# A change to a kernel

A Trainium2 kernel in raw Bass. Each change is traced through the code before it is run; then its result is given, and at the end why.

## The inputs

From the reference program:

~~~python
D_MODEL = 1024
BATCH = 1
SEQ = 1024
DEPTH = 2
DEC_BATCH = 8
DEC_SEQ = 4
PAST_LEN = 4096
PAGE_SIZE = 128
EPS = 1e-6
POOL_GROUPS = 4
POOL_GC = 64
POOL_W = POOL_GROUPS * POOL_GC
POOL_WINDOWS = (2, 4, 8, 16)
POOL_BUF = 15
MLA_H = 8
Q_LORA = 256
KV_LORA = 128
NOPE = 64
ROPE_DIM = 32
V_DIM = 64
MLA_W = MLA_H * V_DIM
ROPE_BASE = 10000.0
MLA_SCALE = (NOPE + ROPE_DIM) ** -0.5
Q_BLOCK = 128
GLA_H = 4
GLA_DK = 32
GLA_DV = 64
GLA_W = GLA_H * GLA_DV
GATE_RANK = 16
GATE_TAU = 16.0
GLA_CHUNK = 64
IN_WIDTHS = (POOL_W, Q_LORA, KV_LORA, ROPE_DIM, GLA_H * GLA_DK, GLA_H * GLA_DK, GLA_W, GATE_RANK, GLA_W)
IN_SPLITS = tuple(int(s) for s in np.cumsum(IN_WIDTHS)[:-1])
P_IN = sum(IN_WIDTHS)
MIX_W = POOL_W + MLA_W + GLA_W
N_MEM = 256
X_H = 4
X_HD = 128
X_W = X_H * X_HD
N_GROUPS = 4
EXP_PER_GROUP = 8
N_EXPERTS = N_GROUPS * EXP_PER_GROUP
TOP_K = 2
D_EXPERT = 256
MOE_BLOCK = 128
kernel_name = 'hybrid_pool_mla_gla_hiermoe_step'
~~~

The reference program's inputs, by name, type and shape:

~~~text
x_prompt: float32 [1, 1024, 1024]
x_sample: float32 [8, 4, 1024]
mem_prompt: float32 [1, 256, 1024]
cache_ckv: float32 [2, 320, 128, 128]
cache_kpe: float32 [2, 320, 128, 32]
page_table: int32 [8, 32]
state_pool: float32 [2, 8, 15, 256]
state_gla: float32 [2, 8, 4, 32, 64]
cache_mem_k: float32 [2, 8, 256, 4, 128]
cache_mem_v: float32 [2, 8, 256, 4, 128]
g_mix: float32 [2, 1024]
w_in: float32 [2, 1024, 1456]
w_pool: float32 [2, 4, 64, 64]
pool_scale: float32 [2, 256]
g_qn: float32 [2, 256]
w_uq: float32 [2, 256, 768]
g_kvn: float32 [2, 128]
w_uk: float32 [2, 128, 8, 64]
w_uv: float32 [2, 128, 8, 64]
w_gk2: float32 [2, 16, 128]
b_gk: float32 [2, 128]
g_gla: float32 [2, 64]
w_out: float32 [2, 1024, 1024]
g_x: float32 [2, 1024]
g_mem: float32 [2, 1024]
w_xq: float32 [2, 1024, 512]
w_xk: float32 [2, 1024, 512]
w_xv: float32 [2, 1024, 512]
w_xo: float32 [2, 512, 1024]
g_ffn: float32 [2, 1024]
w_rg: float32 [2, 1024, 4]
b_rg: float32 [2, 4]
w_re: float32 [2, 1024, 32]
b_re: float32 [2, 32]
w_eg: float32 [2, 32, 1024, 256]
w_eu: float32 [2, 32, 1024, 256]
w_ed: float32 [2, 32, 256, 1024]
g_final: float32 [1024]
~~~

## The kernel

This version passes the check below. Parts that the changes do not touch are left out, as marked.

~~~python
from contextlib import ExitStack
import numpy as np
import concourse.bass as bass
from concourse import mybir
F32 = mybir.dt.float32
I32 = mybir.dt.int32
U8 = mybir.dt.uint8
ALU = mybir.AluOpType
ACT = mybir.ActivationFunctionType
AX = mybir.AxisListType.X
P = 128
DEPTH, D, SEQ, DB, DT = 2, 1024, 1024, 8, 4
KT = D // P
ND = DB * DT
TOK = SEQ + ND
NCH = 3
CH = TOK // NCH
NT = SEQ // P
EPS = 1e-6
H, NOPE, ROPE, VD = 8, 64, 32, 64
QK = NOPE + ROPE
MLA_SCALE = float(QK) ** -0.5
GH, GK, GV = 4, 32, 64
# ... lines 24 to 30 left out
BLK = PAST // P
# ... lines 32 to 42 left out
NSLOT = 3
# ... lines 44 to 56 left out
def turn_slots():
    at = {}
    for p in FIRST:
        at[0, p] = len(at)
    for i in range(PAIRS):
        for s, qb in enumerate(ORDER):
            for e in range(2):
                for half in range(1 + qb // 4):
                    at[i, s, e, half] = len(at)
            if s == 0 and i >= 1:
                at[i - 1, "scale", 0] = len(at)
            if s == NT - 1:
                at[i, "scale", 1] = len(at)
            if i + 1 < PAIRS:
                for p in AHEAD[s]:
                    at[i + 1, p] = len(at)
    at[PAIRS - 1, "scale", 0] = len(at)
    return at
SLOT = turn_slots()
BARRIERS = (2, 3, 4, 5, 9)
BY_DVE = tuple(range(0, NT + 1, 2))
BY_POOL = tuple(t for t in range(NT + 1) if t not in BY_DVE)
X_ORDER = (0, 1, 2, NT) + tuple(range(3, NT))
_c = {}
_at = 0
for _n, _w in (("ident", 128), ("ones", 128), ("causal", 128), ("below", 128), ("headmask", GH), ("bdmask", GW),
               ("newmask", DB * ND), ("rowbatch", DB), ("colbatch", DB * ND), ("pool_inv", 2), ("pool_fix", 32),
               ("iota32", 32), ("steps128", 8), ("pmod", 1), ("over", OVER), ("sel", ND)):
    _c[_n] = (_at, _w)
    _at += _w
NCONST = _at
_v = {}
_at = 0
for _n, _w in (("g_mix", 8), ("g_x", 8), ("g_ffn", 8), ("g_mem", 8), ("g_qn", 2), ("g_kvn", 1), ("b_gk", 1),
               ("pool_scale", 2), ("g_gla", 1), ("g_next", 8)):
    _v[_n] = (_at, _w)
    _at += _w
NVEC = _at
def constants():
    c = np.zeros((P, NCONST), np.float32)
    def put(name, a):
        at, w = _c[name]
        c[:, at:at + w] = np.asarray(a, np.float32).reshape(-1, w) if np.ndim(a) == 2 else a
    i = np.arange(P)
    put("ident", np.eye(P))
# ... lines 102 to 132 left out
def build(nc, ins, outs):
    with ExitStack() as ctx:
# ... lines 135 to 137 left out
        def sem(name):
            s = ctx.enter_context(nc.semaphore(name))
            sems.append(s)
            return s
# ... lines 142 to 156 left out
        ps = ctx.enter_context(nc.psum_tensor("ps", [P, 8, 512], F32))
# ... lines 158 to 165 left out
        MIX, XN, PR, VG = 0, W, 2 * W, 3 * W
        SC = 3 * W + (NT + 1) * 512
        def con(name, rows=P):
            at, w = _c[name]
            return consts[0:rows, at:at + w]
        def gain(name, k=0, rows=P):
            at, _ = _v[name]
            return vec[0:rows, at + k:at + k + 1]
        ident, ones = con("ident"), con("ones")
# ... lines 175 to 194 left out
        qpe_dec = view(SC + 1792, DB, 4, ND)
# ... lines 196 to 224 left out
        ck = [view(XN + j * 5120, BLK, P) for j in range(NSLOT)]
        kr_c = [view(XN + j * 5120 + 4096, BLK, ROPE) for j in range(NSLOT)]
        HB = BLK // 2
        ct, k4 = view(XN + NSLOT * 5120, 2, HB, P), view(XN + NSLOT * 5120 + 4096, 2, 512)
        pd, pdt = view(XN + NSLOT * 5120 + 5120, 2 * 512), view(S2, 2, 512)
# ... lines 230 to 255 left out
        both = view(R + 1764, NT + 2, NE)
# ... lines 257 to 289 left out
        z_done, z_evac, gate_e = sem("z_done"), sem("z_evac"), sem("gate_e")
        pooled, pool_mm, pool_evac = sem("pooled"), sem("pool_mm"), sem("pool_evac")
        vv_done, vv_evac, wuv_full = sem("vv_done"), sem("vv_evac"), sem("wuv_full")
        utr_done, utr_evac, states_stored = sem("utr_done"), sem("utr_evac"), sem("states_stored")
        w_full = [sem(f"w_full{j}") for j in range(2)]
        s_done, nmax_ready, p_ready = sem("s_done"), sem("nmax_ready"), sem("p_ready")
        tp_done = sem("tp_done")
        tp_free = [sem(f"tp_free{j}") for j in range(2)]
        qswap_full = [[sem(f"qswap_high{e}"), sem(f"qswap_low{e}")] for e in range(2)]
        q_rope, rec_ready = sem("q_rope"), sem("rec_ready")
        y_free = sem("y_free")
        g_sub, g_exp, g_pool, g_dve = sem("g_sub"), sem("g_exp"), sem("g_pool"), sem("g_dve")
        at_done, at_free = sem("at_done"), sem("at_free")
        kt_done, kt_evac, st_done, st_ready = sem("kt_done"), sem("kt_evac"), sem("st_done"), sem("st_ready")
        o_done, o_evac, o_root, o_norm = sem("o_done"), sem("o_evac"), sem("o_root"), sem("o_norm")
        ot_done, ot_evac, ds_full = sem("ot_done"), sem("ot_evac"), sem("ds_full")
        dkt_ready = sem("dkt_ready")
        g_zero = sem("g_zero")
        turned, k4_done, k4_evac = sem("turned"), sem("k4_done"), sem("k4_evac")
        turn_free = [sem("turn_free_act"), sem("turn_free_dve")]
        sc_done, m_ready, pd_ready, pv_done, o_kept = sem("sc_done"), sem("m_ready"), sem("pd_ready"), sem("pv_done"), sem("o_kept")
        tail_pe, tail_dve = sem("tail_pe"), sem("tail_dve")
        ck_full = [sem(f"ck_full{j}") for j in range(NSLOT)]
        mem_full, wxv_full, sq_added, mssq_ready = sem("mem_full"), sem("wxv_full"), sem("sq_added"), sem("mssq_ready")
        mstd_ready, mnorm_ready, mv_done, mv_evac = sem("mstd_ready"), sem("mnorm_ready"), sem("mv_done"), sem("mv_evac")
        qm_ready = sem("qm_ready")
        xs_done, xm_ready, xp_ready = sem("xs_done"), sem("xm_ready"), sem("xp_ready")
        xt_done, xt_evac, xv_done = sem("xt_done"), sem("xt_evac"), sem("xv_done")
        xon_ready, xot_done, xot_evac = sem("xon_ready"), sem("xot_done"), sem("xot_evac")
        kd_full, vd_full = sem("kd_full"), sem("vd_full")
        wr_full, lg_done, lg_evac, lt_done = sem("wr_full"), sem("lg_done"), sem("lg_evac"), sem("lt_done")
        rx_in, rx_out = sem("rx_in"), sem("rx_out")
        both_ready, ranked, routed = sem("both_ready"), sem("ranked"), sem("routed")
        xr_done, xr_evac, xg_ready = sem("xr_done"), sem("xr_evac"), sem("xg_ready")
        hot_ready, tabled, idx_ready = sem("hot_ready"), sem("tabled"), sem("idx_ready")
        row_moved = [sem(f"row_moved{j}") for j in range(4)]
        we_full, xb_full, y_sent = [sem(f"we_full{j}") for j in range(4)], [sem(f"xb_full{j}") for j in range(2)], [sem(f"y_sent{j}") for j in range(2)]
# ... lines 327 to 333 left out
        def combined(t):
            return (c_ready, BY_DVE.index(t) + 1) if t in BY_DVE else (c_pool, BY_POOL.index(t) + 1)
# ... lines 336 to 364 left out
        chunks = [(c, slice(c * CH, (c + 1) * CH)) for c in range(NCH)]
        block = ctx.enter_context(nc.Block())
        @block.sync
        def _(sp):
# ... lines 369 to 381 left out
            with sp.Fori(0, DEPTH) as l:
# ... lines 383 to 428 left out
                for i in range(PAIRS):
                    for e in range(2):
                        if i >= 1:
                            sp.wait_ge(q_rope, 4 * i - 3 + e)
                        swap_load(2 * i + e, 0, (1, 2), slice(512, TOK))
                    if i == 0:
                        pair_load(1)
                    for e in range(2):
                        if i >= 1:
                            sp.wait_ge(q_rope, 4 * i - 1 + e)
                        swap_load(2 * i + e, 1, (0,), slice(0, 512))
# ... lines 440 to 518 left out
        def _(pe):
            pe.wait_ge(setup, 48)
            def token_sums(c):
                pe.wait_ge(sq_ready, c + 1)
                if c == 2:
                    pe.wait_ge(std_ready, 1)
                for k in range(KT):
                    mm = pe.matmul(ps[:, 6 + c % 2, 0:CH], ones, sq[:, k, chunks[c][1]], start=k == 0, stop=k == KT - 1)
                mm.then_inc(ssq_ready, 1)
            for c in range(NCH):
                token_sums(c)
            with pe.Fori(0, DEPTH) as l:
# ... lines 531 to 537 left out
                def linear(groups, first, use, src, units=8, per=1, normed=None):
# ... lines 539 to 545 left out
                    def body(i):
                        for j in range(RING * per):
                            n = first + RING * per * i + j
# ... lines 549 to 578 left out
                for k in range(2):
                    pe.transpose(ps[0:POOL_BUF, 6, k * P:(k + 1) * P], pr[:, k, SEQ - POOL_BUF:SEQ], ident)
                for k in range(2):
                    mm = pe.transpose(ps[0:ND, 7, k * P:(k + 1) * P], pr[:, k, SEQ:TOK], ident)
# ... lines 583 to 626 left out
                def project(i, piece):
# ... lines 628 to 630 left out
                    tok = (slice(0, 512), slice(512, 1024), slice(SEQ, TOK))[c]
# ... lines 632 to 661 left out
                def transposes(i, s, e):
                    qb = ORDER[s]
                    pe.wait_ge(p_ready, 16 * i + 2 * s + e + 1)
                    for half in range(1 + qb // 4):
                        m = SLOT[i, s, e, half]
                        bank = slot_free(m)
                        for kb in range(4 * half, min(4 * half + 4, qb + 1)):
                            mm = pe.transpose(ps[:, bank, (kb % 4) * P:(kb % 4 + 1) * P], prob[:, e, kb * P:(kb + 1) * P], ident)
# ... lines 670 to 685 left out
                def scale(i, hf):
# ... lines 687 to 689 left out
                    for qb in range(4):
                        for e in range(2):
                            mm = pe.matmul(ps[64 * e:64 * e + 64, bank, qb * P:(qb + 1) * P],
                                           row_rec[:, i % 2, e, 4 * hf + qb:4 * hf + qb + 1].broadcast_to([P, 64]), ident,
# ... lines 694 to 726 left out
                def levels(n):
# ... lines 728 to 733 left out
                    for lv in range(NL):
                        for h in range(GH):
                            r = slice(GK * h, GK * (h + 1))
                            pe.matmul(ps[:, h, lv * HALF:(lv + 1) * HALF], g_k[r, p, lv, :], g_q[r, p, lv, :], start=True, stop=True)
                    pe.matmul(ps[:, 5, 0:GH], g_qk[:, p, :], con("headmask"), start=True, stop=True).then_inc(at_done, 1)
                def turn_kt(n):
                    pe.wait_ge(g_pool, 2 * n + 2)
                    pe.wait_ge(st_ready, n + 1)
                    pe.transpose(ps[:, 7, 0:P], g_kt[:, n % 2, :], ident).then_inc(kt_done, 1)
                def outputs(n):
# ... lines 744 to 746 left out
                    pe.matmul(ps[:, 4, 0:GW], g_qe[:, n % 2, :], state, start=True, stop=False, skip_group_check=True)
                    for h in range(GH):
                        mm = pe.matmul(ps[:, 4, h * GV:(h + 1) * GV], g_att[:, n % 2, h, :], vg[:, n, h * GV:(h + 1) * GV],
                                       start=False, stop=h == GH - 1, skip_group_check=True)
# ... lines 751 to 754 left out
                def turn_o(n):
# ... lines 756 to 758 left out
                    for k in range(2):
                        at = GW * (n % 2) + k * P
                        mm = pe.transpose(ps[:, 6, at:at + P], g_o[:, n % 4, k * P:(k + 1) * P], ident)
# ... lines 762 to 780 left out
                pe.transpose(ps[0:ND, 7, 0:P], g_kt[:, 0, 0:ND], ident).then_inc(kt_done, 1)
                pe.wait_ge(ds_full, 16 * GH)
                pe.wait_ge(at_free, NT + 1)
                for b in range(DB):
                    pe.matmul(ps[0:ND, 4, 0:GW], d_qe[:, b, :], d_state[:, b, :], start=b == 0, stop=False, skip_group_check=True)
                for h in range(GH):
                    mm = pe.matmul(ps[0:ND, 4, h * GV:(h + 1) * GV], g_att[0:ND, 0, h, 0:ND], vg[0:ND, NT, h * GV:(h + 1) * GV],
                                   start=False, stop=h == GH - 1, skip_group_check=True)
# ... lines 789 to 791 left out
                    if b >= 2:
                        pe.wait_ge(st_ready, NT + 1 + b - 1)
                    pe.matmul(ps[:, 7 - 2 * (b % 2), 0:GW], d_kt[0:ND, b, :], vg[0:ND, NT, 0:GW],
                              start=True, stop=True).then_inc(st_done, 1)
                pe.wait_ge(o_norm, NT + 1)
                pe.wait_ge(ot_evac, NT)
                for k in range(2):
                    mm = pe.transpose(ps[:, 6, k * ND:(k + 1) * ND], g_o[0:ND, 0, k * P:(k + 1) * P], ident[0:ND, 0:ND])
                mm.then_inc(ot_done, 1)
                stage_end(pe, 3)
                pe.wait_ge(tail_dve, 1)
                pe.transpose(ps[:, 3, 0:P], ckv_rep.rearrange("p r k -> p (r k)"), ident).then_inc(tail_pe, 1)
                for n in range(DB):
                    out = ps[0:ND, 7, n * ND:(n + 1) * ND]
                    pe.matmul(out, q_dec[:, n, :], ckv_new, start=True, stop=False)
                    mm = pe.matmul(out, qpe_new[64:96, n, :], kr_new[64:96, :], start=False, stop=True)
                mm.then_inc(tail_pe, 1)
                def ring_turns(u, blocks):
                    if u >= 2:
                        pe.wait_ge(turn_free[u % 2], u // 2)
                    for j, b in enumerate(blocks):
                        mm = pe.transpose(ps[:, u % 2, j * P:(j + 1) * P], b, ident)
                    mm.then_inc(turned, 1)
                def turn_half(n, h, u):
                    s = n % NSLOT
                    for g in range(4):
                        ring_turns(u + g, [ck[s][:, HB * h + 4 * g + j, :] for j in range(4)])
                    if 2 * n + h >= 1:
                        pe.wait_ge(k4_evac, 2 * n + h)
                    for g in range(4):
                        mm = pe.transpose(ps[:, 2, g * P:(g + 1) * P],
                                          kr_c[s][:, HB * h + 4 * g:HB * h + 4 * g + 4, :].rearrange("p j r -> p (j r)"), ident)
                    mm.then_inc(k4_done, 1)
                def turn_probs(n, u):
                    pe.wait_ge(pd_ready, n + 2)
                    for g in range(2):
                        ring_turns(u + g, [pd[:, (4 * g + j) * P:(4 * g + j + 1) * P] for j in range(4)])
                def latent_scores(n, h, first):
                    bank = 4 + 2 * (n % 2) + h
                    for j in range(4):
                        mm = pe.matmul(ps[ND * j:ND * (j + 1), bank, :].rearrange("p (g k) -> p g k", g=4), q_dec[:, n, :],
                                       ct[:, h].rearrange("p (g j) k -> p g j k", j=4)[:, :, j, :],
                                       start=first, stop=not first, skip_group_check=True)
                    return mm
                def rope_scores(n, h, first):
                    return pe.matmul(ps[:, 4 + 2 * (n % 2) + h, :], qpe_dec[:, n, :, :].rearrange("p j q -> p (j q)"), k4[:, h, :],
                                     start=first, stop=not first, skip_group_check=True)
                def half_ready(n, h, u):
                    pe.wait_ge(turn_free[0], (u + 4) // 2)
                    pe.wait_ge(turn_free[1], (u + 4) // 2)
                    pe.wait_ge(k4_evac, 2 * n + h + 1)
                def values(n, u):
                    pe.wait_ge(turn_free[0], (u + 2) // 2)
                    pe.wait_ge(turn_free[1], (u + 2) // 2)
                    if n >= 1:
                        pe.wait_ge(o_kept, n)
                    for g in range(8):
                        for j in range(4):
                            mm = pe.matmul(ps[ND * j:ND * (j + 1), 3, 0:P],
                                           pdt[:, g // 4, (g % 4) * P + ND * j:(g % 4) * P + ND * (j + 1)],
                                           ck[n % NSLOT][:, 4 * g + j, :], start=g == 0, stop=g == 7, skip_group_check=True)
                    mm.then_inc(pv_done, 1)
                u = 0
                for n in range(DB):
                    pe.wait_ge(ck_full[n % NSLOT], 32 * (n // NSLOT + 1))
# ... lines 857 to 861 left out
                        turn_probs(n - 1, up)
                        u += 2
                    u1 = u
                    turn_half(n, 1, u1)
                    u = u1 + 4
                    half_ready(n, 0, u0)
                    rope_scores(n, 0, True)
                    latent_scores(n, 0, False)
                    if n == 1:
                        pe.wait_ge(tail_dve, 3)
                    if n >= 1:
                        values(n - 1, up)
                    half_ready(n, 1, u1)
                    latent_scores(n, 1, True)
                    rope_scores(n, 1, False).then_inc(sc_done, 1)
                pe.wait_ge(pd_ready, DB + 1)
                pe.wait_ge(tail_dve, 4)
                pe.wait_ge(k4_evac, 2 * DB)
                pe.transpose(ps[0:DB, 2, 0:P], m_all, ident)
                pe.transpose(ps[0:DB, 2, P:P + ND], m_new[0:ND, :], ident[0:ND, 0:ND])
                pe.transpose(ps[0:DB, 2, 160:160 + P], l_all, ident)
                pe.transpose(ps[0:DB, 2, 160 + P:320], l_new[0:ND, :], ident[0:ND, 0:ND]).then_inc(tail_pe, 1)
                turn_probs(DB - 1, u)
                values(DB - 1, u)
                pe.wait_ge(tail_dve, 6)
                pe.transpose(ps[:, 2, 0:DB], st_e[0:DB, 0:4, :].rearrange("p j q -> p (j q)"), ident[0:DB, 0:DB])
                pe.transpose(ps[0:ND, 2, DB:2 * DB], st_e[0:DB, 4, :], ident[0:DB, 0:DB]).then_inc(tail_pe, 1)
                pe.wait_ge(tail_dve, 7)
                for g in range(2):
                    mm = pe.transpose(ps[:, 2, 64 + g * ND:64 + (g + 1) * ND], pn_w[0:ND, 4 * g:4 * g + 4, :].rearrange("p b k -> p (b k)"),
                                      ident[0:ND, 0:ND])
                mm.then_inc(tail_pe, 1)
                pe.wait_ge(tail_dve, 8)
                pe.wait_ge(o_kept, DB)
                for n in range(DB):
                    r = slice(ND * (n % 4), ND * (n % 4) + ND)
# ... lines 898 to 902 left out
                for h in range(H):
                    mm = pe.matmul(ps[64 * (h % 2):64 * (h % 2) + 64, 5, (h // 2) * ND:(h // 2 + 1) * ND],
                                   wuv[:, h * VD:(h + 1) * VD], o_lat[:, h].rearrange("p b t -> p (b t)"),
                                   start=True, stop=True, skip_group_check=True)
# ... lines 907 to 931 left out
                def x_scores(i):
# ... lines 933 to 939 left out
                    else:
                        pe.wait_ge(qm_ready, XH)
                        pe.wait_ge(kd_full, 16 * DB)
                        for b in range(DB):
                            for h in range(XH):
                                mm = pe.matmul(ps[ND * h:ND * (h + 1), 2 * p, 0:NMEM], d_qm[:, h, b, :], kd[b][:, h, :],
                                               start=b == 0, stop=b == DB - 1, skip_group_check=True)
                    mm.then_inc(xs_done, 1)
                def x_turn(i):
                    p, t = i % 2, X_ORDER[i]
                    pe.wait_ge(xp_ready, i + 1)
                    for g in range(2):
                        if i >= 1:
                            pe.wait_ge(xt_evac, 2 * i - 1 + g)
                        for h in range(XH if t < NT else 1):
                            mm = pe.transpose(ps[:, 4 + g, h * P:(h + 1) * P], px[:, p, h, g * P:(g + 1) * P], ident)
                        mm.then_inc(xt_done, 1)
                def x_values(i):
# ... lines 958 to 968 left out
                    else:
                        pe.wait_ge(vd_full, 16 * DB)
                        for b in range(DB):
                            for g in range(2):
                                for h in range(XH):
                                    mm = pe.matmul(ps[ND * h:ND * (h + 1), 6, 0:P], d_pt[:, g, h, b, :], vd[b][:, g, h * P:(h + 1) * P],
                                                   start=b + g == 0, stop=b == DB - 1 and g == 1, skip_group_check=True)
                    mm.then_inc(xv_done, 1)
                def x_back(i):
# ... lines 978 to 981 left out
                    for h in range(XH if t < NT else 1):
                        mm = pe.transpose(ps[:, 7, h * P:(h + 1) * P], xon[:, p, h, :], ident)
# ... lines 984 to 1007 left out
                def logits(k):
# ... lines 1009 to 1011 left out
                    for c, tok in chunks:
                        mm = pe.matmul(lg_at[c], w_r[:, k, :], xn[:, k, tok], start=k == 0, stop=k == KT - 1, skip_group_check=True)
# ... lines 1014 to 1029 left out
                for t in range(NT + 1):
                    mm = pe.transpose(ps[:, 3, t * NR:(t + 1) * NR], lgt[0:NR, t * P:(t + 1) * P], ident[0:NR, 0:NR])
                mm.then_inc(lt_done, 1)
                def rows_of(t):
# ... lines 1034 to 1036 left out
                    for k in range(KT):
                        b = (k // 4) + (0 if t % 2 == 0 else 6)
                        mm = pe.transpose(ps[0:m, b, (k % 4) * P:(k % 4 + 1) * P], xn[:, k, t * P:t * P + m], ident)
# ... lines 1040 to 1056 left out
                def turn_x(n, p, full):
                    pe.wait_ge(xb_full[p], full)
                    pe.wait_ge(tx_evac, n)
                    for k in range(KT):
                        mm = pe.transpose(ps[:, k // 4, (k % 4) * P:(k % 4 + 1) * P], xb[:, p, k * P:(k + 1) * P], ident)
# ... lines 1062 to 1068 left out
                def turn_h(n):
                    pe.wait_ge(h_ready, n + 1)
                    pe.wait_ge(ht_evac, n)
                    for k in range(2):
                        mm = pe.transpose(ps[:, 6, k * P:(k + 1) * P], h_b[:, k * P:(k + 1) * P], ident)
# ... lines 1074 to 1103 left out
                            with pe.If(n_over > 4 * i + j):
                                n = NE + 4 * i + j
                                turn_x(n, j % 2, 16 * (NE // 2 + 2 * i + j // 2 + 1))
                                gate_up(n, j % 2, j, 16 * (NE // 4 + i + 1))
                                turn_h(n)
                                down(n, j % 2, j)
                end_layer(pe, l)
                pe.sem_inc(turn, 1)
                for t in range(NT + 1):
                    m = P if t < NT else ND
                    if t >= 2:
                        pe.wait_ge(c_added, t - 1)
                    pe.wait_ge(*combined(t))
                    for k in range(KT):
                        mm = pe.transpose(ps[:, 2 * (t % 2) + k // 4, (k % 4) * m:(k % 4 + 1) * m], comb[0:m, t % 3, k * P:(k + 1) * P],
                                          ident[0:m, 0:m])
                    mm.then_inc(c_done, 1)
                    if t == 5:
                        token_sums(0)
                    if t == NT - 1:
                        token_sums(1)
                token_sums(2)
                pe.wait_ge(c_added, NT + 1)
        @block.scalar
        def _(act):
            step = Steps(act, act_step)
            act.wait_ge(setup, 48)
            def token_squares(tok):
                return act.activation(sq[:, :, tok], x[:, :, tok], ACT.Square, scale=D ** -0.5)
            def token_root(c):
                act.wait_ge(ssq_ready, c + 1)
                act.activation(rstd_n[:, chunks[c][1]], ps[:, 6 + c % 2, 0:CH], ACT.Sqrt, bias=EPS).then_inc(std_ready, 1)
            act.sem_inc(lin_evac, 2)
            for c, tok in chunks:
                act.wait_ge(x_moved[c], loaded[c])
                token_squares(tok).then_inc(sq_ready, 1)
            for c in range(NCH):
                token_root(c)
            with act.Fori(0, DEPTH) as l:
                def squares_of(n, dst, k):
                    act.wait_ge(lin_evac, n + 1 + 2)
                    act.activation(dst[:, k, :], x[:, k, :], ACT.Square, scale=D ** -0.5).then_inc(sq_ready, 1)
# ... lines 1146 to 1150 left out
                for j in range(IN_MT):
# ... lines 1152 to 1154 left out
                    act.activation(pr[:, j, :].rearrange("p (c n) -> p c n", c=NCH), ps[:, (j % 2) * NCH:(j % 2 + 1) * NCH, 0:CH],
                                   ACT.Copy, scale=DSZ if j == 6 else 1.0).then_inc(lin_evac, 1)
# ... lines 1157 to 1165 left out
                act.activation(u_out[0:POOL_BUF, 0, :], ps[0:POOL_BUF, 6, 0:GW], ACT.Copy).then_inc(utr_evac, 1)
                act.activation(u_out[0:ND, 1, :], ps[0:ND, 7, 0:GW], ACT.Copy).then_inc(utr_evac, 1)
                for t in range(NT + 1):
                    m = P if t < NT else ND
                    act.wait_ge(vg_done, t + 1)
                    if t < NT:
                        act.activation(silu[:, t, :], ps[:, 6 + t % 2, GW:512], ACT.Exp, scale=-1.0).then_inc(gate_e, 1)
                        act.activation(vg[:, t, :], ps[:, 6 + t % 2, :], ACT.Copy).then_inc(vg_evac, 1)
                    else:
# ... lines 1175 to 1177 left out
                        for g in range(4):
                            last = act.activation(vg[0:ND, t, P * g:P * (g + 1)], new[g], ACT.Copy)
# ... lines 1180 to 1191 left out
                    if t == 5:
                        act.wait_ge(pool_mm, 1)
                        for k in range(2):
                            act.activation(mix[:, k, :].rearrange("p (c n) -> p c n", c=NCH), ps[:, k * NCH:(k + 1) * NCH, 0:CH],
                                           ACT.Copy, scale=gain("pool_scale", k)).then_inc(pool_evac, 1)
                step.sync()
                step.restart()
                def keep_values(t):
                    act.wait_ge(vv_done, t + 1)
                    act.activation(vv[t // 4][:, t % 4, :], ps[:, 6 + t % 2, :], ACT.Copy).then_inc(vv_evac, 1)
                def evacuate(i, s, e):
                    qb = ORDER[s]
                    for half in range(1 + qb // 4):
# ... lines 1205 to 1207 left out
                        act.activation(pt[:, e, 512 * half:512 * half + w], ps[:, 4 + m % 2, 0:w], ACT.Copy).then_inc(tp_free[m % 2], 1)
# ... lines 1209 to 1214 left out
                def keep_scale(i, hf):
# ... lines 1216 to 1218 left out
                    act.activation(row_scale, ps[:, 4 + m % 2, :], ACT.Copy).then_inc(tp_free[m % 2], 1)
# ... lines 1220 to 1254 left out
                def take_kt(n, w):
                    act.wait_ge(kt_done, n + 1)
                    act.activation(g_ktt[0:w, n % 2, :], ps[0:w, 7, 0:P], ACT.Copy).then_inc(kt_evac, 1)
                def head_squares(n, w):
                    act.wait_ge(o_evac, n + 1)
                    for h in range(GH):
                        c = slice(h * GV, (h + 1) * GV)
# ... lines 1262 to 1265 left out
                def take_ot(n, w, cols):
                    act.wait_ge(ot_done, min(n + 2 - n % 2, NT + 1))
                    at = GW * (n % 2)
                    act.activation(mix[:, 6:8, cols], ps[:, 6, at:at + 2 * w].rearrange("p (k t) -> p k t", k=2), ACT.Copy,
# ... lines 1270 to 1273 left out
                for n in range(NT):
# ... lines 1275 to 1282 left out
                    if n >= 2 and n % 2 == 0:
                        for m in (n - 2, n - 1):
                            take_ot(m, P, slice(P * m, P * (m + 1)))
# ... lines 1286 to 1289 left out
                act.activation(g_last[:, 0, :], g_b[:, 0, 0:ND].rearrange("p (b t) -> p b t", b=DB)[:, :, DT - 1], ACT.Exp).then_inc(g_exp, 1)
                for m in (NT - 2, NT - 1):
                    take_ot(m, P, slice(P * m, P * (m + 1)))
                take_kt(NT, ND)
                head_squares(NT, ND)
                roots_of(ND, 1)
                take_ot(NT, ND, slice(SEQ, TOK))
                act.wait_ge(st_ready, NT + DB + 1)
                for h in range(GH):
                    rows, cols = slice(GK * h, GK * (h + 1)), slice(GV * h, GV * (h + 1))
                    act.dma_start(outs["gla_p"][bass.ds(l, 1), h].rearrange("a k v -> (a k) v"), state[rows, cols]).then_inc(states_stored, 16)
                    act.dma_start(outs["gla_s"][bass.ds(l, 1), :, h].rearrange("a b k v -> (a k) b v"), d_state[rows, :, cols]).then_inc(states_stored, 16)
                act.wait_ge(states_stored, 16 * (DB + 4 + 2 * GH))
                step.sync()
                step.restart()
                stage_end(act, 3)
                def take_turn(u, dst):
                    act.wait_ge(turned, u + 1)
                    act.activation(dst, ps[:, 0, :], ACT.Copy).then_inc(turn_free[0], 1)
                def probs(n):
                    act.wait_ge(m_ready, n + 1)
                    act.activation(pd, ps[:, 4 + 2 * (n % 2):6 + 2 * (n % 2), :].rearrange("p a n -> p (a n)"), ACT.Exp,
                                   bias=m_neg[:, n:n + 1], scale=MLA_SCALE, accum_out=l_all[:, n:n + 1]).then_inc(pd_ready, 1)
                act.wait_ge(tail_dve, 3)
                act.activation(p_new[0:ND], p_new[0:ND], ACT.Exp, scale=MLA_SCALE).then_inc(pd_ready, 1)
                u = 0
                for n in range(DB):
                    for h in range(2):
                        take_turn(u, ct[:, h, 0:4, :].rearrange("p b k -> p (b k)"))
                        if h == 0 and n >= 1:
                            probs(n - 1)
                        take_turn(u + 2, ct[:, h, 8:12, :].rearrange("p b k -> p (b k)"))
                        u += 4
                        if h == 0 and n >= 1:
                            take_turn(u, pdt[:, 0, :])
                            u += 2
                    act.wait_ge(k4_done, 2 * n + 2)
                    act.activation(k4[:, 1, :], ps[:, 2, :], ACT.Copy).then_inc(k4_evac, 1)
                probs(DB - 1)
                take_turn(u, pdt[:, 0, :])
                act.wait_ge(tail_dve, 5)
                act.activation(st_e[0:DB], st_d[0:DB], ACT.Exp, scale=MLA_SCALE).then_inc(pd_ready, 1)
                act.wait_ge(tail_pe, 7)
                act.activation(mix[:, 2:6, SEQ:TOK], ps[:, 5, 0:4 * ND].rearrange("p (k t) -> p k t", k=4), ACT.Copy).then_inc(act_step, 1)
                step.n += 1
                step.sync()
                step.restart()
                stage_end(act, 4)
                act.wait_ge(mem_full, 16)
                act.activation(mem_sq, mem, ACT.Square, scale=D ** -0.5).then_inc(sq_ready, 1)
                for k in range(KT):
                    if k == RING:
                        act.wait_ge(mssq_ready, 1)
                        act.activation(mem_r, ps[:, 6, 0:NMEM], ACT.Sqrt, bias=EPS).then_inc(mstd_ready, 1)
                    squares_of(IN_MT + k, sq, k)
                stage_end(act, 5)
                roots(ps, rstd[:, 0, :], CH, NCH, NCH, ssq_ready, std_ready)
                for j in range(XK_MT):
                    act.wait_ge(lin_done, IN_MT + OUT_MT + j + 1)
                    act.activation(mk[:, j, :], ps[:, (j % 2) * NCH, 0:NMEM], ACT.Copy).then_inc(lin_evac, 1)
                for t in range(2):
                    act.wait_ge(mv_done, t + 1)
                    act.activation(mv[:, t, :], ps[:, 6 + t, :], ACT.Copy).then_inc(mv_evac, 1)
# ... lines 1353 to 1363 left out
                def keep_pt(i):
                    for g in range(2):
                        act.wait_ge(xt_done, 2 * i + g + 1)
                        act.activation(pxt[:, i % 2, g, :], ps[:, 4 + g, :], ACT.Copy).then_inc(xt_evac, 1)
# ... lines 1368 to 1375 left out
                for k in range(KT):
                    act.wait_ge(lin_evac, IN_MT + OUT_MT + XK_MT + XQ_MT + k + 1 + 2)
                    act.activation(xn[:, k, :], x[:, k, :], ACT.Copy, scale=gain("g_ffn", k)).then_inc(xg_ready, 1)
                    act.activation(xsum if k == 0 else xsq[:, k % 2, :], x[:, k, :], ACT.Square, scale=D ** -0.5).then_inc(sq_ready, 1)
                for c, tok in chunks:
                    act.wait_ge(lg_done, c + 1)
                    act.activation(lgt[0:NR, tok], lg_at[c], ACT.Copy).then_inc(lg_evac, 1)
# ... lines 1383 to 1386 left out
                for t in range(NT + 1):
# ... lines 1388 to 1392 left out
                    act.activation(xr[0:m, t % 4, :].rearrange("p (a n) -> p a n", a=2), ps[0:m, b:b + 2, :], ACT.Copy,
# ... lines 1394 to 1400 left out
                def keep_h(n, p):
                    act.wait_ge(ht_done, n + 1)
                    act.activation(h_t[:, p].rearrange("p k t -> p (k t)"), ps[:, 6, 0:DE], ACT.Copy).then_inc(ht_evac, 1)
                def keep_y(n, p):
# ... lines 1405 to 1407 left out
                    act.activation(y_sb[:, p, :].rearrange("p (a n) -> p a n", a=2), ps[:, 4:6, :], ACT.Copy).then_inc(dn_evac, 1)
# ... lines 1409 to 1437 left out
                for t in range(NT + 1):
# ... lines 1439 to 1442 left out
                    if t in BY_POOL:
                        step(act.activation(yg[:, t % 4, 1, :], yg[:, t % 4, 1, :], ACT.Copy, scale=gates[:, 1, t:t + 1]))
                    act.activation(comb[0:m, t % 3, :], yg[0:m, t % 4, 0, :], ACT.Copy, scale=gates[0:m, 0, t:t + 1]).then_inc(c_half, 1)
# ... lines 1446 to 1453 left out
                step.mark(token_squares(slice(2 * CH, SEQ)))
                token_root(1)
                act.wait_ge(c_added, NT + 1)
                step.mark(token_squares(slice(SEQ, TOK)))
# ... lines 1458 to 1462 left out
        def _(dve):
# ... lines 1464 to 1482 left out
            with dve.Fori(0, DEPTH) as l:
                def norm(base, tiles, src, dst, g, r, width, count, ready, done):
                    for c in range(count):
                        tok = slice(c * width, (c + 1) * width)
                        dve.wait_ge(ready, base + c + 1)
                        step(dve.reciprocal(r[:, tok], r[:, tok]))
                        for k in range(tiles):
                            last = dve.scalar_tensor_tensor(out=dst[:, k, tok], in0=src[:, k, tok], scalar=gain(g, k),
# ... lines 1491 to 1518 left out
                groups = ((slice(0, 64), 0, a, da), (slice(64, 128), 0, b2, d2), (slice(0, 64), 1, a, da), (slice(64, 128), 1, b2, d2))
                fix = con("pool_fix").rearrange("p (k n) -> p k n", k=2)
                for rows, k, s_, _ in groups:
                    step.mark(dve.tensor_tensor(s_[rows, k, 0:16], s_[rows, k, 0:16], fix[rows, k, :], ALU.mult))
                step.sync()
                inv = con("pool_inv")
                fresh = [ds_[rows, k, :, POOL_BUF:E] for rows, k, _, ds_ in groups]
                for (rows, k, s_, _), f in zip(groups, fresh):
                    step.mark(dve.tensor_scalar(s_[rows, k, 0:SEQ], s_[rows, k, 0:SEQ], inv[rows, k:k + 1], None, ALU.mult))
                    step.mark(dve.tensor_scalar(f, f, inv[rows, k:k + 1], None, ALU.mult))
                step.sync()
                for (rows, k, s_, _), f in zip(groups, fresh):
                    step.mark(dve.tensor_tensor(a[rows, k, 0:SEQ], s_[rows, k, 0:SEQ], u[rows, k, 0:SEQ], ALU.subtract))
                    last = dve.tensor_tensor(a[rows, k, SEQ:TOK].rearrange("p (b t) -> p b t", b=DB), f,
                                              dbuf[rows, k, :, POOL_BUF:E], ALU.subtract)
# ... lines 1534 to 1574 left out
                def keep_piece(i, piece):
# ... lines 1576 to 1578 left out
                    tok = (slice(0, 512), slice(512, 1024), slice(SEQ, TOK))[c]
# ... lines 1580 to 1589 left out
                def q_pe(i, e):
# ... lines 1591 to 1593 left out
                    for j in range(4):
                        step.mark(dve.tensor_copy(qpe_dec[32 * j:32 * j + 32, :, j, DT * h:DT * (h + 1)], src))
                    step.mark(dve.tensor_copy(qpe_new[64:96, :, DT * h:DT * (h + 1)], src))
                def inverse(i, hf):
                    dve.wait_ge(p_ready, 16 * i + 14 + 2 * (1 - hf))
                    own = slice(4 * hf, 4 * hf + 4)
# ... lines 1600 to 1638 left out
                def begin(n):
                    p = n % 2
                    cols = slice(n * P, (n + 1) * P)
# ... lines 1642 to 1649 left out
                def take_levels(n):
                    dve.wait_ge(at_done, n + 1)
                    for lv, z in enumerate(LEVELS):
                        dst = g_att[:, n % 2].rearrange("p h (n two z) -> p h n two z", two=2, z=z)[:, :, :, 1, :]
                        mask = split(lmask[:, lv, :], z)[:, :, 1, :].unsqueeze(1).broadcast_to([P, GH, P // (2 * z), z])
                        src = ps[:, 0:GH, lv * HALF:(lv + 1) * HALF].rearrange("p h (n z) -> p h n z", z=z)
                        step(dve.copy_predicated(dst, mask, src))
# ... lines 1657 to 1670 left out
                def add_state(dst, bank, scale):
                    step(dve.tensor_tensor(g_tmp, ps[:, bank, 0:GW], bd, ALU.mult))
                    dve.scalar_tensor_tensor(out=dst, in0=dst, scalar=scale, in1=g_tmp, op0=ALU.mult, op1=ALU.add).then_inc(st_ready, 1)
# ... lines 1674 to 1722 left out
                dst = g_att[0:ND, 0, :, 0:ND]
                step(dve.tensor_tensor(dst, ps[0:ND, 0, 0:GH * ND].rearrange("p (h t) -> p h t", h=GH),
                                       ident[0:ND, 0:ND].unsqueeze(1).broadcast_to([ND, GH, ND]), ALU.mult))
                for j, lv in ((1, NL - 2), (2, NL - 1)):
                    ins_ = dve.copy_predicated(dst, lmask[0:ND, lv, 0:ND].unsqueeze(1).broadcast_to([ND, GH, ND]),
# ... lines 1728 to 1738 left out
                    dve.wait_ge(st_done, NT + b + 1)
                    dve.wait_ge(st_ready, NT + b + 1)
                    add_state(d_state[:, b, :], 7 - 2 * (b % 2), g_last[:, 0, b:b + 1])
                step.sync()
                step.restart()
                stage_end(dve, 3)
                dve.tensor_copy(ckv_rep, ckv_new.unsqueeze(1).broadcast_to([P, 4, ND])).then_inc(tail_dve, 1)
                dve.wait_ge(tail_pe, 1)
                dve.tensor_copy(ckv_tok, ps[:, 3, 0:P]).then_inc(tail_dve, 1)
                dve.wait_ge(tail_pe, 2)
                step(dve.tensor_tensor(p_new[0:ND], ps[0:ND, 7, 0:DB * ND].rearrange("p (b k) -> p b k", b=DB),
                                       con("newmask", ND).rearrange("p (b k) -> p b k", b=DB), ALU.add))
                step(dve.tensor_reduce(m_new[0:ND, :], p_new[0:ND], AX, ALU.max))
                dve.tensor_tensor(p_new[0:ND], p_new[0:ND], m_new[0:ND, :].unsqueeze(2).broadcast_to([ND, DB, ND]),
                                  ALU.subtract).then_inc(tail_dve, 1)
                def take_turn(u, dst):
                    dve.wait_ge(turned, u + 1)
                    dve.tensor_copy(dst, ps[:, 1, :]).then_inc(turn_free[1], 1)
                def maxima(n):
                    dve.wait_ge(sc_done, n + 1)
                    step(dve.reduce_max(m_all[:, n:n + 1], ps[:, 4 + 2 * (n % 2):6 + 2 * (n % 2), :].rearrange("p a n -> p (a n)"), AX))
                    dve.tensor_scalar(m_neg[:, n:n + 1], m_all[:, n:n + 1], -MLA_SCALE, None, ALU.mult).then_inc(m_ready, 1)
                def keep_o(n):
                    dve.wait_ge(pv_done, n + 1)
                    dve.tensor_copy(o_part[:, n, :], ps[:, 3, 0:P]).then_inc(o_kept, 1)
                u = 0
                for n in range(DB):
                    if n >= 1:
                        maxima(n - 1)
                    for h in range(2):
                        take_turn(u + 1, ct[:, h, 4:8, :].rearrange("p b k -> p (b k)"))
                        take_turn(u + 3, ct[:, h, 12:16, :].rearrange("p b k -> p (b k)"))
                        u += 4
                        if h == 0:
                            dve.wait_ge(k4_done, 2 * n + 1)
                            dve.tensor_copy(k4[:, 0, :], ps[:, 2, :]).then_inc(k4_evac, 1)
                            if n >= 1:
                                take_turn(u + 1, pdt[:, 1, :])
                                u += 2
                    if n >= 1:
                        keep_o(n - 1)
                dve.wait_ge(pd_ready, 1)
                step.mark(dve.tensor_reduce(l_new[0:ND, :], p_new[0:ND], AX, ALU.add))
                maxima(DB - 1)
                step.sync()
                dve.sem_inc(tail_dve, 1)
                dve.wait_ge(tail_pe, 3)
                step(dve.tensor_copy(st_t[0:DB].rearrange("p a j q -> p (a j q)"), ps[0:DB, 2, 0:320]))
                step(dve.tensor_reduce(st_m[0:DB, :], st_t[0:DB, 0].rearrange("p j q -> p q j"), AX, ALU.max))
                dve.tensor_tensor(st_d[0:DB], st_t[0:DB, 0], st_m[0:DB, :].unsqueeze(1).broadcast_to([DB, 5, ND]),
                                  ALU.subtract).then_inc(tail_dve, 1)
                take_turn(u + 1, pdt[:, 1, :])
                dve.wait_ge(pd_ready, DB + 2)
                step(dve.tensor_tensor(st_d[0:DB], st_e[0:DB], st_t[0:DB, 1], ALU.mult))
                step(dve.tensor_reduce(st_r[0:DB, :], st_d[0:DB].rearrange("p j q -> p q j"), AX, ALU.add))
                step(dve.reciprocal(st_r[0:DB, :], st_r[0:DB, :]))
# ... lines 1795 to 1812 left out
                def add_linear(tiles, first, squares, had, at=0):
                    for j in range(tiles):
                        dve.wait_ge(lin_done, first + j + 1)
# ... lines 1816 to 1873 left out
                def x_keep(i):
                    t = X_ORDER[i]
                    cols, w = (slice(t * P, (t + 1) * P), P) if t < NT else (slice(SEQ, TOK), ND)
# ... lines 1877 to 2032 left out
                for t in range(NT + 2):
                    if t in BY_DVE:
# ... lines 2035 to 2051 left out
        def _(pool):
# ... lines 2053 to 2058 left out
            with pool.Fori(0, DEPTH) as l:
                pool.wait_ge(vg_done, NT + 1)
                step(pool.memset(qpe_dec[:, :, :, :], 0.0))
# ... lines 2062 to 2067 left out
                for i in range(PAIRS):
                    for e in range(2):
                        rope_q(2 * i + e, 0, slice(512, TOK))
                    for e in range(2):
                        rope_q(2 * i + e, 1, slice(0, 512))
# ... lines 2073 to 2080 left out
                for n in range(NT):
                    p = n % 2
                    cols = slice(n * P, (n + 1) * P)
# ... lines 2084 to 2098 left out
                for n in range(DB):
                    if n >= NSLOT:
                        pool.wait_ge(pv_done, n - NSLOT + 1)
                    for dst, cache in ((ck[n % NSLOT], "cache_ckv"), (kr_c[n % NSLOT], "cache_kpe")):
                        pool.indirect_dma_start(dst.rearrange("p j c -> p (j c)"), None,
                                                ins[cache].rearrange("l n (q k) c -> (l n q) (k c)", k=KROW),
                                                bass.IndirectOffsetOnAxis(ap=page_i[:, n:n + 1], axis=0)).then_inc(ck_full[n % NSLOT], 16)
                for j in range(NSLOT):
                    pool.wait_ge(ck_full[j], 32 * ((DB - 1 - j) // NSLOT + 1))
# ... lines 2108 to 2160 left out
def layout(i):
# ... lines 2162 to 2164 left out
    def tiles(w, m=P):
# ... lines 2166 to 2170 left out
    at = np.cumsum([0, 256, 256, 128, ROPE, 128, 128, GW, 16, GW])
# ... lines 2172 to 2179 left out
    for g in range(4):
        r = slice(64 * (g % 2), 64 * (g % 2) + 64)
# ... lines 2182 to 2196 left out
        at, n = _v[name]
# ... lines 2198 to 2222 left out
def kernel(**inputs):
# ... lines 2224 to 2243 left out
    return tuple(np.ascontiguousarray(a) for a in got)
~~~

## The check

Each version is built for the chip and then run in the instruction-level simulator with its race detector on. The run must end, and the outputs must be finite and agree with the reference within bounds. A version can fail by a data race, a semaphore race, a deadlock, NaN or inf, wrong values, a read of memory that it has not written, or a refusal by the build. The simulator fills memory that was never written with NaN and refuses most reads of bytes that still belong to an earlier tile. The race detector takes semaphore waits and drains, with what follows from them, as order. Queue order serves between TensorE's matmuls and transposes, except in the row-tile case below; on another engine it does not order a compute instruction's write after an earlier compute instruction's read, whatever the distance. It also counts as data races, when nothing orders them, two engines on one PSUM bank and 32-partition quadrant, reads included; two matmuls from different row tiles of one tiling mode into one bank and quadrant; and two Pool instructions in which different Q7 cores both read or both write the same 16 partitions, the cores being counted from each operand's start partition. A wait on an engine's compute instruction covers its earlier compute instructions. Most reads of SBUF or PSUM bytes last written under another tensor's name are refused, padding included.

## Change 1, to the kernel above

~~~diff
--- before.py
+++ after.py
@@ -305,7 +305,7 @@
         ot_done, ot_evac, ds_full = sem("ot_done"), sem("ot_evac"), sem("ds_full")
         dkt_ready = sem("dkt_ready")
         g_zero = sem("g_zero")
-        turned, k4_done, k4_evac = sem("turned"), sem("k4_done"), sem("k4_evac")
+        turned, k4_evac = sem("turned"), sem("k4_evac")
         turn_free = [sem("turn_free_act"), sem("turn_free_dve")]
         sc_done, m_ready, pd_ready, pv_done, o_kept = sem("sc_done"), sem("m_ready"), sem("pd_ready"), sem("pv_done"), sem("o_kept")
         tail_pe, tail_dve = sem("tail_pe"), sem("tail_dve")
@@ -807,21 +807,15 @@
                     mm = pe.matmul(out, qpe_new[64:96, n, :], kr_new[64:96, :], start=False, stop=True)
                 mm.then_inc(tail_pe, 1)
                 def ring_turns(u, blocks):
-                    if u >= 2:
-                        pe.wait_ge(turn_free[u % 2], u // 2)
+                    if u >= 3:
+                        pe.wait_ge(turn_free[(u - 3) % 2], (u - 3) // 2 + 1)
                     for j, b in enumerate(blocks):
-                        mm = pe.transpose(ps[:, u % 2, j * P:(j + 1) * P], b, ident)
+                        mm = pe.transpose(ps[:, u % 3, j * P:(j + 1) * P], b, ident)
                     mm.then_inc(turned, 1)
                 def turn_half(n, h, u):
                     s = n % NSLOT
                     for g in range(4):
                         ring_turns(u + g, [ck[s][:, HB * h + 4 * g + j, :] for j in range(4)])
-                    if 2 * n + h >= 1:
-                        pe.wait_ge(k4_evac, 2 * n + h)
-                    for g in range(4):
-                        mm = pe.transpose(ps[:, 2, g * P:(g + 1) * P],
-                                          kr_c[s][:, HB * h + 4 * g:HB * h + 4 * g + 4, :].rearrange("p j r -> p (j r)"), ident)
-                    mm.then_inc(k4_done, 1)
                 def turn_probs(n, u):
                     pe.wait_ge(pd_ready, n + 2)
                     for g in range(2):
@@ -834,8 +828,14 @@
                                        start=first, stop=not first, skip_group_check=True)
                     return mm
                 def rope_scores(n, h, first):
-                    return pe.matmul(ps[:, 4 + 2 * (n % 2) + h, :], qpe_dec[:, n, :, :].rearrange("p j q -> p (j q)"), k4[:, h, :],
-                                     start=first, stop=not first, skip_group_check=True)
+                    keys = k4[:, h, :].rearrange("p (g j k) -> p g j k", g=4, j=4)
+                    for j in range(4):
+                        out = ps[ND * j:ND * (j + 1), 4 + 2 * (n % 2) + h, :].rearrange("p (g a k) -> p g a k", g=4, a=4)
+                        for a in range(4):
+                            rows = slice(ND * a, ND * (a + 1))
+                            mm = pe.matmul(out[:, :, a, :], qpe_dec[rows, n, a, :], keys[rows, :, j, :],
+                                           start=first, stop=not first, skip_group_check=True)
+                    return mm
                 def half_ready(n, h, u):
                     pe.wait_ge(turn_free[0], (u + 4) // 2)
                     pe.wait_ge(turn_free[1], (u + 4) // 2)
@@ -876,7 +876,7 @@
                     rope_scores(n, 1, False).then_inc(sc_done, 1)
                 pe.wait_ge(pd_ready, DB + 1)
                 pe.wait_ge(tail_dve, 4)
-                pe.wait_ge(k4_evac, 2 * DB)
+                pe.wait_ge(turn_free[(u - 1) % 2], (u - 1) // 2 + 1)
                 pe.transpose(ps[0:DB, 2, 0:P], m_all, ident)
                 pe.transpose(ps[0:DB, 2, P:P + ND], m_new[0:ND, :], ident[0:ND, 0:ND])
                 pe.transpose(ps[0:DB, 2, 160:160 + P], l_all, ident)
@@ -1305,7 +1305,7 @@
                 stage_end(act, 3)
                 def take_turn(u, dst):
                     act.wait_ge(turned, u + 1)
-                    act.activation(dst, ps[:, 0, :], ACT.Copy).then_inc(turn_free[0], 1)
+                    act.activation(dst, ps[:, u % 3, :], ACT.Copy).then_inc(turn_free[0], 1)
                 def probs(n):
                     act.wait_ge(m_ready, n + 1)
                     act.activation(pd, ps[:, 4 + 2 * (n % 2):6 + 2 * (n % 2), :].rearrange("p a n -> p (a n)"), ACT.Exp,
@@ -1323,8 +1323,6 @@
                         if h == 0 and n >= 1:
                             take_turn(u, pdt[:, 0, :])
                             u += 2
-                    act.wait_ge(k4_done, 2 * n + 2)
-                    act.activation(k4[:, 1, :], ps[:, 2, :], ACT.Copy).then_inc(k4_evac, 1)
                 probs(DB - 1)
                 take_turn(u, pdt[:, 0, :])
                 act.wait_ge(tail_dve, 5)
@@ -1753,7 +1751,13 @@
                                   ALU.subtract).then_inc(tail_dve, 1)
                 def take_turn(u, dst):
                     dve.wait_ge(turned, u + 1)
-                    dve.tensor_copy(dst, ps[:, 1, :]).then_inc(turn_free[1], 1)
+                    dve.tensor_copy(dst, ps[:, u % 3, :]).then_inc(turn_free[1], 1)
+                def turn_rope(n, h):
+                    if h == 0:
+                        dve.wait_ge(ck_full[n % NSLOT], 32 * (n // NSLOT + 1))
+                    if n >= 1:
+                        dve.wait_ge(sc_done, n)
+                    dve.transpose(k4[:, h, :], kr_c[n % NSLOT][:, HB * h:HB * (h + 1), :].rearrange("p t r -> p (t r)")).then_inc(k4_evac, 1)
                 def maxima(n):
                     dve.wait_ge(sc_done, n + 1)
                     step(dve.reduce_max(m_all[:, n:n + 1], ps[:, 4 + 2 * (n % 2):6 + 2 * (n % 2), :].rearrange("p a n -> p (a n)"), AX))
@@ -1767,14 +1771,15 @@
                         maxima(n - 1)
                     for h in range(2):
                         take_turn(u + 1, ct[:, h, 4:8, :].rearrange("p b k -> p (b k)"))
+                        if h == 0:
+                            turn_rope(n, 0)
                         take_turn(u + 3, ct[:, h, 12:16, :].rearrange("p b k -> p (b k)"))
+                        if h == 0:
+                            turn_rope(n, 1)
                         u += 4
-                        if h == 0:
-                            dve.wait_ge(k4_done, 2 * n + 1)
-                            dve.tensor_copy(k4[:, 0, :], ps[:, 2, :]).then_inc(k4_evac, 1)
-                            if n >= 1:
-                                take_turn(u + 1, pdt[:, 1, :])
-                                u += 2
+                        if h == 0 and n >= 1:
+                            take_turn(u + 1, pdt[:, 1, :])
+                            u += 2
                     if n >= 1:
                         keep_o(n - 1)
                 dve.wait_ge(pd_ready, 1)
~~~

### Trace

1. The diff, hunk by hunk.
   - The semaphore `k4_done` is deleted and `k4_evac` stays.
   - `ring_turns` now uses banks `u % 3` (0, 1, 2), with a wait on turn `u - 3`. `turn_half` loses the PE transposes of `kr_c` into bank 2, together with their `k4_evac` wait and `k4_done` increment.
   - `rope_scores` becomes 16 matmuls of 32 rows each, into banks 4..7.
   - The tail wait before the bank 2 transposes becomes `turn_free[(u - 1) % 2]`.
   - ACT `take_turn` reads bank `u % 3`, and ACT's `k4[:, 1, :]` copy goes.
   - DVE `take_turn` reads bank `u % 3`. A new `turn_rope` transposes `kr_c` into `k4` on DVE.
   - The DVE loop calls `turn_rope(n, 0)` and `turn_rope(n, 1)`, and its bank 2 copy goes.

2. Ring of three banks. Does PE overwrite a bank before its reader is done? Turn 3 writes bank 0 after `turn_free[0] >= 1`, which is the reader of turn 0. Turn 4 writes bank 1 after `turn_free[1] >= 1`, turn 1. Turn 5 writes bank 2 after `turn_free[0] >= 2`, turn 2, taken by ACT. Even turns go to ACT and odd turns to DVE, each in queue order, so count `(u-3)//2 + 1` on parity `(u-3) % 2` is exactly the reader of that bank. In a middle trip, turn 40 uses bank 1 and waits for `turn_free[1] >= 19`; turn 37 is the 19th odd turn. The ring is ordered.

3. Tail of the ring. At the loop's end, turns number 8*8 + 7*2 = 78, so `u = 78`. Turn 77 is in bank 77 % 3 = 2, and the wait is `turn_free[1] >= 39`. Odd turns 1..77 number 39, so bank 2 is free for `m_all`. `turn_probs(DB - 1, 78)` uses banks 0 and 1, so the statistics in bank 2 are not touched.

4. `turn_rope` and its memory. Who fills `kr_c` before DVE reads it? The Pool DMAs do, and `dve.wait_ge(ck_full[n % NSLOT], 32 * (n // NSLOT + 1))` waits for both full increments. The refill of a slot waits on `pv_done` for the batch that used it. `values(n)` follows PE's `half_ready(n, 1, u1)`, which waits for `k4_evac >= 2n + 2`, so both DVE reads precede the refill. The overwrite of `k4` in trip n waits for `sc_done >= n`, the last rope matmul of trip n-1. That also covers the deleted `k4_evac` and `k4_done` waits.

5. Shape and legality of the DVE transpose. The source is 128 by 16*32 = 512 and the destination 128 by 512. The Trainium skill (VectorE page) says the DVE transpose works in independent 32x32 blocks. With t = 4g + j, `keys[rows, :, j, :]` is 32 rows by 4 by 32, and `out[:, :, a, :]` is column 128g + 32a + k, matching the latent layout. `qpe_dec[32a.., n, a, :]` is the nonzero block written in `q_pe`. The addressing is right; whether fp32 is accepted there, the Trainium skill does not say.

6. Progress. Could the new DVE order stall? At n = 0 DVE takes turn 1, transposes half 0, takes turn 3, transposes half 1; these need only turns and cache data. At n = 1, `maxima(0)` has already met `sc_done >= 1`, so the wait inside `turn_rope` adds no new dependency. PE's turns 3 and up depend on ACT and DVE takes that come earlier in those queues. No cycle appears in the printed lines.

7. `rope_scores(0, 0, True)`, run by hand. The bank is 4. For j = 0 the output is partitions 0..31, quadrant 0.
   - a = 0: stationary and moving rows 0..31, columns 0..31 of each group of 128.
   - a = 1: rows 32..63, columns 32..63 of each group, same bank 4, quadrant 0.
   - a = 2: rows 64..95. a = 3: rows 96..127. The target bank and quadrant do not change.
   Every one has K = 32 and M = 32, so all sit in one 32x32 tiling mode and differ in row tile. Disjoint columns of one bank do not separate them.

8. Does anything order these four? The loop body is only `mm = pe.matmul(...)`, with no increment and no wait between. Queue order is what remains. The Trainium skill (PSUM page) states that different row tiles may not access the same bank at the same time, that software must synchronise them, and that two such writes in one bank and quadrant raise the collision. The check's rule excepts row tiles from TensorE queue order. The kernel's own `levels` sends row group h to `ps[:, h, ...]`, a separate bank for each row tile. Here tiles a = 0 and a = 1 meet in bank 4, quadrant 0, unordered: a data race at the first call.

9. The accumulation flags at that call, checked too. For h = 0, `first` is True, so all four matmuls of a quadrant have `start=True`. The Trainium skill (PSUM page) says such a matmul clears the written bits over the whole bank for the quadrants it writes. After a = 3, only its columns keep set bits. `latent_scores(n, 0, False)` then overwrites the columns of a = 0, 1, 2 and loses their rope part. In half 1, latent starts once in each quadrant and the rope matmuls add, so that half's flags are sound. Half 0 would therefore give wrong decode attention, but only at the output comparison.

10. Weighing. The ring, the tail wait, the cache reuse and the DVE order close. Two faults stand: unordered row tiles in one bank and quadrant, met at the first decode batch, and lost rope scores, seen only in the outputs. Both hold on every schedule, and the race is met first. The forecast is a data race.

Verdict before the run: it fails with a data race (chance of passing: 3 in 100).

### Result

The version failed with a data race.

~~~text
PsumBankConflict: PSUM bank conflict (core 0): PE WRITE(ps) and the earlier PE WRITE(ps) both use PSUM bank 4, partitions 0-31, and nothing orders them: the earlier instruction is PE instruction #1522 and engine PE is only synchronized with PE instructions through #1509. PSUM collision: two Tensor Engine matmuls from different row tiles (stationary operands at SBUF partitions 0 and 32, tiling mode 32x32) write the same PSUM bank quadrant (partitions 0-31 and 0-31) without ordering. The PE array runs different row tiles of one tiling mode concurrently; on trn2 this is NRT error 1004 (PSUM_COLLISION) at 4 or more fp32 columns per matmul and silently wrong sums at 1-2 columns.
Prior Instruction I-2723 :  PE Matmult wait:S[k4_evac]>=1 out=[dt.float32@ps_set+2048:[[4096, 32], [128, 4], [1, 32]]] in=[dt.float32@arena_set+27904:[[36624, 32], [128, 4], [1, 32]], dt.float32@arena_set+31744:[[36624, 32], [1, 32]]] start_tensor_calc=True stop_tensor_calc=False tile_size=(32, 32) tile_position=(0, 0) 
Current Instruction I-2724 :  PE Matmult out=[dt.float32@ps_set+2080:[[4096, 32], [128, 4], [1, 32]]] in=[dt.float32@arena_set+1199872:[[36624, 32], [128, 4], [1, 32]], dt.float32@arena_set+1203744:[[36624, 32], [1, 32]]] start_tensor_calc=True stop_tensor_calc=False tile_size=(32, 32) tile_position=(32, 0) 
~~~

## Trying a fix

Step 8 found it: instructions I-2723 and I-2724 are tiles a = 0 and a = 1, SBUF partitions 0 and 32, in bank 4, quadrant 0. One row tile must serve all `a`; the zeros in `qpe_dec` allow full K. Step 9's repeated starts need one clear per quadrant.

~~~diff
--- before.py
+++ after.py
@@ -833,7 +833,6 @@
                         out = ps[ND * j:ND * (j + 1), 4 + 2 * (n % 2) + h, :].rearrange("p (g a k) -> p g a k", g=4, a=4)
                         for a in range(4):
-                            rows = slice(ND * a, ND * (a + 1))
-                            mm = pe.matmul(out[:, :, a, :], qpe_dec[rows, n, a, :], keys[rows, :, j, :],
-                                           start=first, stop=not first, skip_group_check=True)
+                            mm = pe.matmul(out[:, :, a, :], qpe_dec[:, n, a, :], keys[:, :, j, :],
+                                           start=first and a == 0, stop=not first, skip_group_check=True)
                     return mm
                 def half_ready(n, h, u):
~~~

With K = 128 each matmul spans every row group, so queue order serves. The memset zeros leave only block `a`, so each sum is unchanged. The start at a = 0 clears its quadrant's bits; the later tiles overwrite, and latent scores then add everywhere. No semaphore count or space changes. What remains is the fp32 block layout of `dve.transpose`, now first compared with the reference, and any race hidden behind the first stop. Chance of passing: 86 in 100.

The patched version passed the check.

The run confirms order and the outputs against the reference; the patched version was not run on a chip. The patch cures the fault and keeps the DVE transposes and the three-bank ring. It gives up the 32-row tiles. "One row tile must serve all `a`" is too strong: semaphore waits between the row tiles would also order them. No run tested the start-flag line alone.

## Why change 1 failed

The deciding rule is in the check and in the Trainium skill's PSUM page: different row tiles of one tiling mode may not write one bank and quadrant without ordering, and queue order does not supply it. Before the change a single `pe.matmul` over all 128 rows of `qpe_dec` protected these lines.

The hazard is real on trn2: the skill page reports error 1004 at four or more fp32 columns per matmul, and these write 128. This kernel was not run on a chip.

The trace in hindsight. The forecast was right, by the real cause. Steps 7 and 8 decided it.

The first result settles that the build took the fp32 `dve.transpose`, which step 5 left open. The patched version's pass adds that its values, read through the addressing of step 5, agree with the reference within bounds. It also bears out the three-bank ring and the tail wait of steps 2 and 3.

Step 9's second fault, lost rope scores in half 0, was not reached by the first run. The patched version mends it along with the race, so no run shows it alone. The last sentence of step 4 is false about the deleted `k4_evac` waits. They kept PE from overwriting bank 2 before the copies into `k4` had read it, which `sc_done` does not cover; with the transposes of `kr_c` gone from bank 2, the ring's waits and the new tail wait guard that bank.

Steps 3 and 6 rested partly on the left-out lines between the `ck_full` wait and `turn_probs`.

To carry over. When a full-height matmul is split into row slices, check that slices in different row tiles of one tiling mode do not write one PSUM bank and quadrant without a semaphore wait or a drain that orders them; disjoint columns do not help. Where matmuls issued after all the slices are to add to what the slices wrote, check also that none but the first one issued sets the start flag there.
